# A change to a kernel

A Trainium2 kernel in Tile. Each change is traced through the code before it is run; then its result is given, and at the end why.

## The inputs

From the reference program:

~~~python
D_MODEL = 1024
BATCH = 1
SEQ = 512
DEPTH = 1
CHUNK = 64
Q_BLOCK = 128
EPS = 1e-6
D_FF = 2816
N_MOD = 9
GDN_HEADS = 4
GDN_DK = 128
GDN_DV = 128
CONV_K = 4
MLA_HEADS = 4
MLA_NOPE = 128
MLA_ROPE = 64
MLA_V = 128
MLA_Q_LORA = 384
MLA_KV_LORA = 256
ROPE_BASE = 10000.0
GDN_WIDTH = GDN_HEADS * GDN_DV
MLA_WIDTH = MLA_HEADS * MLA_V
MIX_WIDTH = GDN_WIDTH + MLA_WIDTH
IN_SPLITS = (GDN_HEADS * GDN_DK,
             GDN_HEADS * GDN_DK,
             GDN_WIDTH,
             GDN_WIDTH,
             GDN_HEADS,
             GDN_HEADS,
             MLA_Q_LORA,
             MLA_KV_LORA,
             MLA_ROPE)
N_IN = sum(IN_SPLITS)
IN_OFFSETS = tuple(int(o) for o in np.cumsum(IN_SPLITS)[:-1])
kernel_name = "hybrid_gdn_mla_macaron_adaln_block"
~~~

The reference program's inputs, by name, type and shape:

~~~text
x: float32 [1, 512, 1024]
c: float32 [1, 1024]
positions: int32 [1, 512]
w_ada: float32 [1, 1024, 9216]
b_ada: float32 [1, 9216]
ffn1_w_in: float32 [1, 1024, 5632]
ffn1_w_out: float32 [1, 2816, 1024]
w_in: float32 [1, 1024, 2760]
gdn_conv_w: float32 [1, 4, 1536]
gdn_a_log: float32 [1, 4]
gdn_dt_bias: float32 [1, 4]
gdn_norm_w: float32 [1, 128]
mla_q_norm_w: float32 [1, 384]
mla_w_uq: float32 [1, 384, 768]
mla_kv_norm_w: float32 [1, 256]
mla_w_ukv: float32 [1, 256, 1024]
qkn_q_nope: float32 [1, 128]
qkn_q_rope: float32 [1, 64]
qkn_k_nope: float32 [1, 128]
qkn_k_rope: float32 [1, 64]
mla_out_norm_w: float32 [1, 128]
w_out: float32 [1, 1024, 1024]
ffn2_w_in: float32 [1, 1024, 5632]
ffn2_w_out: float32 [1, 2816, 1024]
~~~

## The kernel

This version passes the check below. Parts that the changes do not touch are left out, as marked.

~~~python
import math
from contextlib import contextmanager
import numpy as np
import concourse.bass as bass
import concourse.tile as tile
from concourse import mybir
from concourse.masks import make_identity
from concourse._compat import with_exitstack
F32 = mybir.dt.float32
F32R = mybir.dt.float32r
I32 = mybir.dt.int32
AF = mybir.ActivationFunctionType
ALU = mybir.AluOpType
AX = mybir.AxisListType
P = 128
NT = 512
D = 1024
KT = D // P
# ... lines 19 to 22 left out
HALF = NT // 2
# ... lines 24 to 26 left out
SUMMED = (5, 7)
STEPS = {0: "up0", 1: "up1", 3: "s2", 4: "s3", 6: "s1", 9: "s4", 12: "gate1"}
def drain(*gens):
    gens = list(gens)
    while gens:
        for g in list(gens):
            if next(g, "end") == "end":
# ... lines 34 to 41 left out
class Side:
# ... lines 43 to 46 left out
    def step(self, n=1):
        for _ in range(n):
            while len(self.open) < self.wide and self.todo:
                self.open.append(self.todo.pop(0))
# ... lines 51 to 53 left out
            if next(self.open[self.at], "end") == "end":
                self.open.pop(self.at)
# ... lines 56 to 60 left out
class Rates:
    def __init__(self, sides, rates):
        self.sides, self.rates, self.at = sides, rates, 0
    def step(self, n=1):
        self.at += n
        for side, r in zip(self.sides, self.rates):
            side.step(int(self.at * r + .01) - int((self.at - n) * r + .01))
class Block:
    def __init__(self, ctx, tc, ins, out):
# ... lines 70 to 72 left out
        self.wp = ctx.enter_context(tc.tile_pool(name="wp", bufs=4))
# ... lines 74 to 84 left out
    def slot(self, dt=F32, s="s", late=False):
        pool = self.slots if not (late and self.late) else self.late
        return pool.tile([P, NT], dt, tag="slot", name=self.name(s))
# ... lines 88 to 96 left out
    def load(self, dst, src):
        return self.nc.sync.dma_start(dst, src)
    @contextmanager
    def traced(self):
# ... lines 101 to 103 left out
        found += every[next(k for k in reversed(range(len(every))) if every[k] is last) + 1:]
    def follow(self, ins, name):
        self.tc.add_manual_dep(ins, name, mybir.DependencyInfo(
            mybir.DependencyClass.NoSync, mybir.DependencyReason.DATA), reason="issue order")
    @contextmanager
    def in_order(self):
        with self.traced() as block:
            yield
        self.ends = {}
        for i in block:
            if i.engine in self.ends:
                self.follow(i, self.ends[i.engine])
            self.ends[i.engine] = i.name
    @contextmanager
    def matmuls_in_order(self, after=None):
# ... lines 119 to 128 left out
    def behind(self):
        ends = self.ends
        with self.traced() as block:
            yield
        for i in block:
            if i.engine in ends:
                self.follow(i, ends[i.engine])
# ... lines 136 to 156 left out
    def split_w(self, raw, hi, lo, dma=False):
        self.nc.scalar.copy(hi, raw)
        if dma:
            self.nc.scalar.activation(lo, raw, AF.Copy, scale=-1.0)
            self.nc.gpsimd.dma_start(lo.bitcast(F32), raw, accum_op=ALU.add)
            return
        self.nc.vector.tensor_tensor(out=lo, in0=raw, in1=hi.bitcast(F32), op=ALU.subtract)
# ... lines 164 to 166 left out
    def unit(self, src, kts=8, dma=False):
        raw, hi, lo = self.w_tiles()
        self.load(raw[:, :kts, :], src.rearrange("(k p) f -> p k f", p=P))
        self.split_w(raw[:, :kts, :], hi[:, :kts, :], lo[:, :kts, :], dma)
        return hi, lo
    def unit_wide(self, src, dma=False):
        raw, hi, lo = self.w_tiles()
        self.load(raw.rearrange("p (k e) f -> p k (e f)", k=4), src.rearrange("(k p) f -> p k f", p=P))
        self.split_w(raw, hi, lo, dma)
        half = lambda w, e: w.rearrange("p (k e) f -> p k e f", k=4)[:, :, e, :]
        return [(half(hi, e), half(lo, e)) for e in range(2)]
    def unit_krab(self):
        w = self.ins["w_in"][0]
        raw, hi, lo = self.w_tiles()
        self.nc.gpsimd.memset(raw[:, :, 72:], 0.0)
        self.load(raw[:, :, 0:64], w[:, 2696:2760].rearrange("(k p) f -> p k f", p=P))
        self.load(raw[:, :, 64:72], w[:, 2048:2056].rearrange("(k p) f -> p k f", p=P))
        self.split_w(raw, hi, lo)
        return hi, lo
    def plan_units(self):
        ins = self.ins
        cols = lambda w, c, dma=False: self.specs.append(lambda: self.unit(w[:, c:c + P], dma=dma))
# ... lines 189 to 195 left out
        self.specs.append(self.unit_krab)
# ... lines 197 to 200 left out
        for r in (4, 0):
            for t in range(0, KT, 2):
                self.specs.append(lambda r=r, t=t: self.unit_wide(ins["w_out"][0][r * P:(r + 4) * P, t * P:(t + 2) * P]))
        up(ins["ffn2_w_in"][0], 0, 2, True)
    def prefetch(self, n):
        while len(self.ready) < n and self.specs:
            self.ready.append(self.specs.pop(0)())
# ... lines 208 to 213 left out
    def next_unit(self, ahead=1):
        self.prefetch(1 + ahead)
        return self.ready.pop(0)
    def mm3(self, out, wh, wl, xh, xl, start, stop):
        mm = self.nc.tensor.matmul
        mm(out, wh, xh, start=start, stop=False)
        mm(out, wh, xl, start=False, stop=False)
        mm(out, wl, xh, start=False, stop=stop)
    def dense(self, p, unit, xs, ts=slice(0, NT), k0=0, k1=KT, last=KT - 1, off=0):
        hi, lo = unit
        for k in range(k0, k1):
            xh, xl = xs[k + off]
            self.mm3(p[:, ts], hi[:, k, :], lo[:, k, :], xh[:, ts], xl[:, ts], k + off == 0, k + off == last)
    def setup(self):
        nc, ins = self.nc, self.ins
        self.vecs = self.slot(s="vecs")[:, :P]
        self.load(self.vecs[72:80, :], ins["c"].rearrange("o (t p) -> (o t) p", p=P))
        self.load(self.vecs[0:72, :], ins["b_ada"].rearrange("o (t p) -> (o t) p", p=P))
        xd = ins["x"][0]
        self.xtok = [[self.slot(s="xt") for _ in range(2)] for _ in range(NB)]
        for b in range(NB):
            for j in range(2):
                self.load(self.xtok[b][j], xd[b * P:(b + 1) * P, j * NT:(j + 1) * NT])
        self.ident = self.const([P, P], s="ident")
        make_identity(nc, self.ident)
        self.ones = self.const([P, P], s="ones")
        nc.gpsimd.memset(self.ones, 1.0)
        self.mhalf = self.const([P, 16], s="mhalf")
        nc.gpsimd.memset(self.mhalf, -0.5)
        nc.scalar.activation(self.small(1, "warm"), self.ones[:, 0:1], AF.Silu)
    def phase0(self, tail):
        nc = self.nc
        xall = self.const([P, KT, NT], s="xT")
        self.xT = [xall[:, t, :] for t in range(KT)]
        ss = self.const([P, 2 * NB], s="ss")
        loads = [self.phase0_load(0), self.phase0_load(1)]
        pv = self.aux()
        nc.tensor.transpose(pv[:, :80], self.vecs[:80, :], self.ident[:80, :80])
        self.sc = self.const([P, 8], s="sc")
        nc.scalar.activation(self.sc, pv[:, 72:80], AF.Silu)
        self.vT = self.const([P, 72], s="vT")
        nc.vector.tensor_copy(self.vT, pv[:, :72])
        def raw(b, j):
            pt = self.aux()
            for t in range(4):
                nc.tensor.transpose(pt[:, t * P:(t + 1) * P], self.xtok[b][j][:, t * P:(t + 1) * P], self.ident)
            nc.vector.tensor_copy(xall[:, 4 * j:4 * j + 4, b * P:(b + 1) * P], pt.rearrange("p (t c) -> p t c", t=4))
        tiles = [(b, j) for b in range(NB) for j in range(2)]
        for b, j in tiles:
            nc.scalar.activation(self.slot(s="jk"), self.xtok[b][j], AF.Square, accum_out=ss[:, 2 * b + j:2 * b + j + 1])
        for i in (2, 0, 1, 3):
            raw(*tiles[i])
        v = self.small(NB, "v")
        nc.vector.tensor_reduce(out=v, in_=ss.rearrange("p (b j) -> p b j", j=2), axis=AX.X, op=ALU.add)
        r = self.rms_cols(v, NB, D)
        for i in (4, 5, 6):
            raw(*tiles[i])
        unread = self.aux()
        for _ in range(2):
            nc.tensor.matmul(unread, self.ident, self.xtok[0][0], start=True, stop=True)
        self.c1, self.c2 = self.const([P, KT], s="sh"), self.const([P, KT], s="s1")
        self.new_h()
        self.tm = [self.slot(s="tm") for _ in range(KT)]
        def columns(kt, sg, pg):
            k = slice(kt, kt + 1)
            sums = [pg[:, 256:257], pg[:, 257:258]]
            for m in range(2):
                part = sg[:, m * P:m * P + P]
                if kt in SUMMED:
                    nc.tensor.matmul(sums[m], part, self.ones[:, 0:1], start=True, stop=True)
                else:
                    nc.tensor.transpose(pg[:, 256 + m * P:256 + m * P + P], part, self.ident)
            if kt not in SUMMED:
                both = self.small(2, "cs")
                nc.vector.tensor_reduce(out=both, in_=pg[:, 256:].rearrange("p (m q r) -> p m q r", m=2, q=4)[:, :, :, 0],
                                        axis=AX.X, op=ALU.add)
                sums = [both[:, 0:1], both[:, 1:2]]
            nc.vector.tensor_tensor(out=self.c1[:, k], in0=sums[0], in1=self.vT[:, k], op=ALU.add)
            nc.vector.scalar_tensor_tensor(out=self.c2[:, k], in0=sums[1], scalar=1.0, in1=self.vT[:, 8 + kt:9 + kt],
                                           op0=ALU.add, op1=ALU.add)
        def high(kt):
# ... lines 295 to 307 stand in the diff
            nc.scalar.activation(hh, x, AF.Identity, scale=scale, bias=shift)
            nc.vector.tensor_scalar(out=m, in0=x, scalar1=scale, scalar2=None, op0=ALU.mult)
            if between:
                next(between)
            nc.vector.scalar_tensor_tensor(out=hl, in0=m, scalar=shift, in1=hh.bitcast(F32), op0=ALU.add, op1=ALU.subtract)
        xn = self.slot(s="xn")
        for b in range(NB):
            nc.vector.tensor_scalar(out=xn[:, b * P:(b + 1) * P], in0=self.xtok[b][0][:, :P], scalar1=r[:, b:b + 1],
                                    scalar2=None, op0=ALU.mult)
        dg = self.diag(r)
        cols = self.phase0_cols(0, loads[0][0])
        raw0, wh, wl = (x[:, :6, :] for x in loads[0][1])
        w = wh, wl
        nc.scalar.copy(wh, raw0)
        pt = self.aux()
        for b in range(NB):
            nc.tensor.transpose(pt[:, b * P:(b + 1) * P], xn[:, b * P:(b + 1) * P], self.ident)
        t, m = self.slot(s="hm"), self.tm[0]
        nc.vector.tensor_copy(t, pt)
        columns(0, *cols)
        hh, hl = self.h[0]
        nc.scalar.activation(hh, t, AF.Identity, scale=self.c2[:, 0:1], bias=self.c1[:, 0:1])
        nc.vector.tensor_scalar(out=m, in0=t, scalar1=self.c2[:, 0:1], scalar2=None, op0=ALU.mult)
        nc.vector.scalar_tensor_tensor(out=hl, in0=m, scalar=self.c1[:, 0:1], in1=hh.bitcast(F32), op0=ALU.add,
                                       op1=ALU.subtract)
# ... lines 333 to 386 stand in the diff
                    v.tensor_scalar(out=acc, in0=x, scalar1=sc, scalar2=None, op0=ALU.mult)
                else:
# ... lines 389 to 404 stand in the diff
        pg = self.aux()
        for q in range(4):
            for e in range(2):
                kc = 2 * q + e
                nc.tensor.matmul(pg[32 * q:32 * q + 32, :256], self.sc[:, kc:kc + 1].to_broadcast([P, 32]),
                                 a[:, kc], start=(e == 0), stop=(e == 1), tile_position=(0, 32 * q))
        sg = self.slot(s="sg")[:, :256]
        nc.scalar.copy(sg, pg[:, :256])
        return sg, pg
    def new_h(self):
        self.h = [(self.slot(F32R, "hh"), self.slot(F32R, "hl")) for _ in range(KT)]
    def rstd_diag(self, v):
        return self.diag(self.rms_cols(v, v.shape[1], D))
    def diag(self, r):
        nc = self.nc
        n = r.shape[1]
        dg = self.slot(s="dg")
        for i in range(n):
            nc.vector.tensor_scalar(out=dg[:, i * P:(i + 1) * P], in0=self.ident, scalar1=r[:, i:i + 1], scalar2=None,
                                    op0=ALU.mult)
        return dg
    def spread_diag(self, dg, n):
        nc = self.nc
        pr = self.aux()
        nc.tensor.matmul(pr[:, :n * P], self.ones, dg[:, :n * P], start=True, stop=True)
        rb = self.slot(s="rb")
        nc.scalar.copy(rb[:, :n * P], pr[:, :n * P])
        return rb
    def modulate(self, kts, ts, rb, scale, shift, kept=None):
        nc = self.nc
        w = ts.stop - ts.start
        def low(kt, t):
            hh, hl = self.h[kt]
            nc.vector.scalar_tensor_tensor(out=hl[:, ts], in0=t, scalar=shift[:, kt:kt + 1],
                                           in1=hh[:, ts].bitcast(F32), op0=ALU.add, op1=ALU.subtract)
        last = None
        for kt in kts:
            t = kept[kt][:, ts] if kept else self.slot(s="hm")[:, :w]
            nc.vector.scalar_tensor_tensor(out=t, in0=self.xT[kt][:, ts], scalar=scale[:, kt:kt + 1], in1=rb[:, :w],
                                           op0=ALU.mult, op1=ALU.mult)
            self.modulated = nc.scalar.activation(self.h[kt][0][:, ts], t, AF.Identity, bias=shift[:, kt:kt + 1]).ins.name
            if last:
                low(*last)
            last = (kt, t)
        low(*last)
    def square_in(self, t, ts, acc, pool=True):
        nc = self.nc
        w = ts.stop - ts.start
        if t == 0:
            nc.scalar.activation(acc[:, ts], self.xT[t][:, ts], AF.Square)
            return
        sq = self.slot(s="sq")
        self.squared = nc.scalar.activation(sq[:, :w], self.xT[t][:, ts], AF.Square).ins.name
        eng = nc.gpsimd if pool and w < NT and ts.start == 0 else nc.vector
        eng.tensor_tensor(out=acc[:, ts], in0=acc[:, ts], in1=sq[:, :w], op=ALU.add)
    def norm_half(self, half, acc, j, keep=False):
        ts = slice(half * HALF, half * HALF + HALF)
        dg = self.rstd_diag(self.colsum(acc[:, ts]))
        yield
        rb = self.spread_diag(dg, HALF // P)
        for k in range(0, KT, 2):
            self.modulate(range(k, k + 2), ts, rb, self.mod[j + 1], self.mod[j], self.tm if keep else None)
            yield
    def first_units(self, n, nb, lead, marks, before=None):
        units = [self.next_unit(ahead=0) for _ in range(n)]
        ps = [self.acc() for _ in range(n)]
        first = [(kt, i) for kt in range(KT) for i in range(lead)] + [(kt, i) for i in range(lead, n) for kt in range(KT)]
        mm = self.nc.tensor.matmul
        lag = 4
        def low(i, kt, ts):
            mm(ps[i][:, ts], units[i][1][:, kt, :], self.h[kt][0][:, ts], start=False, stop=kt == KT - 1)
        with self.matmuls_in_order(self.last_mm):
            ts = slice(0, HALF)
            for at, (kt, i) in enumerate(first):
                if i:
                    hi, (xh, xl) = units[i][0], self.h[kt]
                    mm(ps[i][:, ts], hi[:, kt, :], xh[:, ts], start=kt == 0, stop=False)
                    mm(ps[i][:, ts], hi[:, kt, :], xl[:, ts], start=False, stop=False)
                    if kt >= lag:
                        low(i, kt - lag, ts)
                    if kt == KT - 1:
                        for k in range(KT - lag, KT):
                            low(i, k, ts)
                else:
                    self.dense(ps[i], units[i], self.h, ts, kt, kt + 1)
                if at in marks:
                    next(nb, None)
# ... lines 492 to 494 left out
            for kt in range(KT):
# ... lines 496 to 510 left out
    def ada(self, groups, ahead, rest=4, early=0):
        nc = self.nc
        a1 = self.ins["w_ada"][0]
        steps = [(g, c, kc) for g in groups for c in g for kc in range(KT)]
        tiles, accs, waiting, loaded = {}, {}, [], 0
        def tile(i, s):
            return self.early.tile([P, NT], F32, tag="slot", name=self.name(s)) if i < early else self.slot(s=s)
        def load(to):
            nonlocal loaded
            for i in range(loaded, min(to, len(steps))):
                _, c, kc = steps[i]
                tiles[i] = tile(i, "ar")
                o = 2 * D + c * NT
                nc.gpsimd.dma_start(tiles[i], a1[kc * P:(kc + 1) * P, o:o + NT])
                loaded = i + 1
        load(ahead(0))
        yield
        for i, (g, c, kc) in enumerate(steps):
            a, sc = tiles.pop(i), self.sc[:, kc:kc + 1]
            if kc == 0:
                acc = accs[c] = tile(i + len(g) * KT, "aa")
# ... lines 532 to 534 left out
            load(i + ahead(i) + 1)
            if waiting and i >= waiting[0][0] and next(waiting[0][1], "end") == "end":
                waiting.pop(0)
            if (c, kc) == (g[-1], KT - 1):
                waiting.append((i + rest, self.ada_columns(g[0], [accs.pop(x) for x in g])))
# ... lines 540 to 585 left out
    def ffn1(self):
# ... lines 587 to 589 left out
        raws, split = {}, {}
# ... lines 591 to 594 left out
        def tail():
            for i in range(6, 10):
                raws[i] = self.raw_unit(w1, i)
            for i in (6, 7):
                drain(self.unit_split(raws, split, i))
        with self.in_order():
            with self.tc.tile_pool(name="p0", bufs=3) as self.p0:
# ... lines 602 to 607 left out
            close = self.ffn_pairs(w1, ins["ffn1_w_out"][0], lambda: self.mod[2], FIRST, raws, split, accs, side)
            last = self.tc.tile_pool(name="wx", bufs=3)
            leave = close(last.__enter__())
        with self.behind():
# ... lines 612 to 615 left out
    def raw_unit(self, w1, i):
        t = self.wp.tile([P, 8, P], F32, tag="wr", name=self.name("wr"))
        c = (i % 2) * DFF + (i // 2) * P
        self.load(t, w1[:, c:c + P].rearrange("(k p) f -> p k f", p=P))
        return t
    def unit_split(self, raws, split, i):
        hi, lo = (self.wp.tile([P, 8, P], F32R, tag=t, name=self.name(t)) for t in ("wh", "wl"))
        self.nc.scalar.copy(hi, raws[i])
        split[i] = hi, lo
        yield
        self.nc.vector.tensor_tensor(out=lo, in0=raws[i], in1=hi.bitcast(F32), op=ALU.subtract)
    def glu_steps(self, accs, f):
# ... lines 628 to 634 left out
        self.act.append((ah, al))
        yield
        nc.vector.tensor_tensor(out=al, in0=a, in1=ah.bitcast(F32), op=ALU.subtract)
    def staggered(self, steps):
        waiting = None
        for g in steps:
# ... lines 641 to 643 left out
            next(g, None)
            if waiting:
                next(waiting, None)
            waiting = g
        next(waiting, None)
    def store(self, t, blocks):
# ... lines 650 to 652 left out
        for i, b in enumerate(blocks):
            nc.tensor.transpose(p[:, i * P:(i + 1) * P], self.xT[t][:, b * P:(b + 1) * P], self.ident)
        o = self.slot(s="o")
        nc.scalar.copy(o[:, :n * P], p[:, :n * P])
        self.load(self.out[0][b0 * P:(b0 + n) * P, t * P:(t + 1) * P].rearrange("(b p) n -> p b n", p=P),
                  o[:, :n * P].rearrange("p (b n) -> p b n", b=n))
    def store_blocks(self, t):
        nc = self.nc
        o = self.slot(s="o")
        nc.vector.transpose(out=o, in_=self.xT[t])
        dst = self.out[0][:, t * P:(t + 1) * P].rearrange("(j a) n -> a j n", a=32)
        for i in range(0, P, 32):
            self.load(dst[:, :, i:i + 32], o[i:i + 32, :].rearrange("a (j b) -> a j b", b=32))
    def ffn2(self, nb):
        ins = self.ins
        w1 = ins["ffn2_w_in"][0]
        with self.tc.tile_pool(name="ws", bufs=1) as self.ws:
            ps = self.first_units(3, nb, 2, (8, 18, 15), self.modulated)
            with self.in_order():
                self.act = []
                self.new_sums(self.mod[6])
                close = self.ffn_pairs(w1, ins["ffn2_w_out"][0], lambda: self.mod[8], PLAIN, {},
                                       {3: self.next_unit(ahead=0)}, dict(enumerate(ps)))
        with self.tc.tile_pool(name="wx", bufs=3) as wx:
            with self.behind(), self.in_order():
# ... lines 678 to 682 left out
    def token_sums(self, k, which, late=False):
        nc, v = self.nc, self.nc.vector
        a, b = self.tm[k], self.tm[k + 4]
        lo, hi = slice(0, HALF), slice(HALF, NT)
# ... lines 687 to 702 left out
        for name, part in zip(names, (lo, hi)):
            self.T[name].append((fh[:, part], fl[:, part]))
# ... lines 705 to 707 left out
    def pair_tasks(self, w, f, base, add, room=None, side=None, early=False):
# ... lines 709 to 712 left out
        def tiles(names, tags, dt, bufs):
            for n, tag in zip(names, tags):
                r[n] = self.ws.tile([P, 2 * NT], dt, tag=tag, name=self.name(tag), bufs=bufs)
        def load():
            for n, c in (("g", f * P), ("u", DFF + f * P)):
                t = self.wp.tile([P, 8, P], F32, tag="wr", name=self.name("wr"))
                self.load(t, w[:, c:c + P].rearrange("(k p) f -> p k f", p=P))
                r[n] = flat(t)
        def sums():
# ... lines 722 to 728 left out
        def hi(name, src, part=slice(0, 2 * NT)):
            def go():
# ... lines 731 to 738 left out
                elif name == "y":
# ... lines 740 to 745 left out
        def lo(name, src, part=slice(0, 2 * NT)):
# ... lines 747 to 779 left out
        def act_low():
            al = self.slot(F32R, "al")
            v.tensor_tensor(out=al, in0=r["cc"], in1=r["ah"].bitcast(F32), op=ALU.subtract)
            self.act.append((r["ah"], al))
        r["do"] = dict(load=load, sums=sums, sums2=sums2)
        for n, src, part in (("u", "u", slice(0, 2 * NT)), ("x", "x", slice(0, 2 * NT)), ("y", "y", slice(0, 2 * NT)), ("g1", "g", B)):
            r["do"][n] = hi(n, src, part), lo(n, src, part)
        ahead = 2 if early else 0
        if side:
            before = ((-9 - ahead, load), (-6 - ahead, hi("u", "u")), (-5 - ahead, lo("u", "u")), (-4 - ahead, add_low),
                      (-5, sums), (-3, sums2), (-2, hi("x", "x")), (-1, lo("x", "x")), (-1, hi("y", "y")),
                      (0, lo("y", "y")), (0, hi("g1", "g", B)), (1, lo("g1", "g", B)))
        else:
            before = ((-11, load), (-7, sums), (-5, sums2), (-6, hi("u", "u")), (-4, lo("u", "u")), (-4, hi("x", "x")),
# ... lines 794 to 801 left out
    def product(self, r, what):
# ... lines 803 to 805 left out
        b = lambda k0, ts: [(self.h[k][0][:, ts], self.h[k][1][:, ts]) for k in range(k0, k0 + 4)]
# ... lines 807 to 811 left out
        mm, kw = self.nc.tensor.matmul, dict(skip_group_check=True)
        for k, (xh, xl) in enumerate(xs):
# ... lines 814 to 816 left out
            mm(out, wh, xh, start=start and k == 0, stop=False, **kw)
            mm(out, wh, xl, start=False, stop=False, **kw)
            mm(out, wl, xh, start=False, stop=stop and k == 3, **kw)
    def enter1(self, raws, split, products, glu, tick, side, w1):
        unit = lambda i: self.unit_split(raws, split, i)
        step = (side.step, 4)
        def load(i):
            raws[i] = self.raw_unit(w1, i)
        self.staggered([glu(0), (products, 6), unit(8), glu(1), (load, 10), unit(9), (products, 7), glu(2), (load, 11), step,
                        unit(10), (tick, -9), (products, 8), step, unit(11), glu(3), (tick, -6), (products, 9), step,
                        (tick, -4), (products, 10), step, (tick, -3), glu(4), (products, 11), step, glu(5)])
    def enter2(self, raws, split, products, glu, pairs, first, w1):
        do, do1 = pairs[0]["do"], pairs[1]["do"]
        unit = lambda i: self.unit_split(raws, split, i)
# ... lines 831 to 833 left out
        self.staggered([T(0), T(1), T(2), unit(4), glu(0), (products, 3), T(3), unit(5), (do["load"],), (products, 4), T(4),
                        glu(1), unit(6), T(5), (products, 5), of(do["sums"]), of(do["sums2"]), unit(7), (first[0],), T(6),
                        of(do["u"]), glu(2), (products, 6), of(do["x"]), (do1["load"],), T(7), of(do["y"]), of(tuple(first[1:])),
                        (products, 7), glu(3), of(do["g1"])])
    def ffn_pairs(self, w1, w2, gate, plain, raws, split, accs, side=None):
# ... lines 839 to 841 left out
        add = lambda at, go: tasks.setdefault(at, []).append(go)
# ... lines 843 to 849 left out
        def whole(g, f):
            def load(i):
                raws[i] = self.raw_unit(w1, i)
            for e in range(2):
                i, s, r = 2 * f + e, 8 * g + 4 * e, {}
                add(s - 9, lambda i=i: load(i))
                add(s - 4, lambda i=i, r=r: next(r.setdefault("g", self.unit_split(raws, split, i))))
                add(s - 3, lambda r=r: next(r["g"], None))
            r = {}
            tasks.setdefault(8 * g + 8, []).insert(0, lambda: next(r.setdefault("g", self.glu_steps(accs, f))))
            tasks.setdefault(8 * g + 9, []).insert(0, lambda: next(r["g"], None))
        def piece(g, f, o):
# ... lines 862 to 864 left out
            self.dense(accs[i], split[i], self.h, k0=k, k1=k + 2)
        for g, f in enumerate(grid):
            whole(g, f)
        if side:
            for i, k in enumerate((0, 4, 1, 5, 2, 6, 3, 7)):
                t = self.token_sums(k % 4, k // 4, True)
                for at in range(3):
                    add(5 * i + at, lambda t=t: next(t, None))
        def tick(to):
            for at in sorted(t for t in tasks if t <= to):
                for go in tasks.pop(at):
                    go()
        def finish(t, ts, p):
            nc.vector.scalar_tensor_tensor(out=self.xT[t][:, ts], in0=p[:, ts], scalar=gate()[:, t:t + 1],
                                           in1=self.xT[t][:, ts], op0=ALU.mult, op1=ALU.add)
        def down(k0, m, start, rate):
            r, first = {}, None
            def load(i):
                raw, hi, lo = self.w_tiles()
                self.load(raw.rearrange("p (k e) f -> p k (e f)", k=4),
                          w2[k0 * P:(k0 + m) * P, 2 * i * P:(2 * i + 2) * P].rearrange("(k p) f -> p k f", p=P))
                r[i] = raw, hi, lo
            def low(i):
                raw, hi, lo = r[i]
                nc.vector.tensor_tensor(out=lo, in0=raw, in1=hi.bitcast(F32), op=ALU.subtract)
            def k_step(t, k):
# ... lines 891 to 894 left out
                xh, xl = self.act[k0 + k]
                self.mm3(r["p"], half(hi), half(lo), xh, xl, k == 0, k == m - 1)
# ... lines 897 to 900 left out
            for i in range(KT // 2):
                s = at(2 * m * i)
                do = [lambda i=i: load(i), lambda i=i: nc.scalar.copy(r[i][1], r[i][0]), lambda i=i: low(i)]
                if s < 4 and not side:
                    first = do
                    continue
                for a, go in zip((8, 4, 3), do):
                    add(s - a, go)
            for t in range(KT):
                for k in range(m):
                    fill.setdefault(at(t * m + k), []).append(lambda t=t, k=k: k_step(t, k))
# ... lines 912 to 920 left out
        def products(i):
            accs[i] = self.aux() if i in ((6, 7) if side else (3,)) else self.acc()
            self.dense(accs[i], split[i], self.h)
        glu = lambda f: self.glu_steps(accs, f)
        if side:
            self.enter1(raws, split, products, glu, tick, side, w1)
        else:
            self.enter2(raws, split, products, glu, pairs, d0, w1)
        k0, m = 16, 6
        units, ends = {}, {}
        def unit_load(t):
            raw = self.wp.tile([P, 8, P], F32, tag="wr", name=self.name("wr"))[:, :m, :]
            self.load(raw, w2[k0 * P:(k0 + m) * P, t * P:(t + 1) * P].rearrange("(k p) f -> p k f", p=P))
            units[t] = [raw]
# ... lines 935 to 937 left out
        def unit_lo(t):
            raw, hi, lo = units[t]
            nc.vector.tensor_tensor(out=lo, in0=raw, in1=hi.bitcast(F32), op=ALU.subtract)
        def steps_of(t, a, b, ts=full):
            if t not in ends:
                ends[t] = self.aux() if t in ((3, 6, 7) if side else (3,)) else self.acc()
            self.dense(ends[t], units[t][1:], self.act[k0:], ts, a, b, m - 1)
# ... lines 945 to 951 left out
        for s in range(0, stop + 13):
            if s == begin - 7 and side:
                self.early_pool.__exit__(None, None, None)
                sums = self.tc.tile_pool(name="ws", bufs=1)
                self.ws = sums.__enter__()
# ... lines 957 to 962 left out
            for go in fill.pop(s, []):
# ... lines 964 to 971 left out
        if side:
            sums.__exit__(None, None, None)
            side.flush()
        first = (slice(0, HALF),) if side else ()
        def close(pool):
# ... lines 977 to 993 left out
            for t in range(4):
                ts = first[0] if first and t == 3 else full
                finish(t, ts, ends[t])
# ... lines 997 to 1002 left out
        def leave1():
            accum = self.accum
            halves = [slice(0, HALF), slice(HALF, NT)]
            with self.matmuls_in_order(self.ends[mybir.EngineType.PE]):
                for half, ts in enumerate(halves):
                    for t in range(4 - half, KT):
                        for k in (0, 3):
                            steps_of(t, k, k + 3, ts)
                            if half and (t, k) in ((3, 3), (5, 0), (5, 3)):
                                next(na, None)
                        finish(t, ts, ends[t])
                        self.square_in(t, ts, accum, False)
                        if not half and t in (4, KT - 1):
# ... lines 1016 to 1021 left out
        def leave2():
            for e in range(4):
                self.store_blocks(e)
            for t in range(4, KT - 1):
                steps_of(t, 0, m)
                finish(t, full, ends[t])
                if t < KT - 2:
                    self.store_blocks(t)
            t = KT - 1
            ends[t] = self.acc()
            for half in range(2):
                ts = slice(half * HALF, half * HALF + HALF)
                steps_of(t, 0, m, ts)
                finish(t, ts, ends[t])
# ... lines 1036 to 1043 left out
    def mixer_consts(self):
# ... lines 1045 to 1048 left out
        with self.tc.issue_after(self.loaded.ins):
            self.load(cw[:48, :], ins["gdn_conv_w"][0].rearrange("j (t p) -> (j t) p", p=P))
            self.load(pos_i, ins["positions"].rearrange("o (b p) -> (o b) p", p=P))
            row = 48
            self.vcol = {}
            for name, n in (("mla_q_norm_w", 3), ("mla_kv_norm_w", 2), ("gdn_norm_w", 1), ("qkn_q_nope", 1),
                            ("qkn_k_nope", 1), ("mla_out_norm_w", 1)):
                self.load(cw[row:row + n, :], ins[name].rearrange("o (t p) -> (o t) p", p=P))
# ... lines 1057 to 1059 left out
            for name, n in (("gdn_a_log", 4), ("gdn_dt_bias", 4), ("qkn_q_rope", 64), ("qkn_k_rope", 64)):
                self.load(vb[:, o:o + n], ins[name][0].partition_broadcast(P))
# ... lines 1062 to 1103 left out
    def masks(self):
# ... lines 1105 to 1108 left out
        self.emask = next(room)
# ... lines 1110 to 1112 left out
        self.triu = next(room)
# ... lines 1114 to 1116 left out
        pair = next(room)
# ... lines 1118 to 1133 left out
    def sincos(self, ang):
# ... lines 1135 to 1137 left out
        for bits in (9, 20, 32, 44):
            c = math.floor(rest * 2.0 ** bits) / 2.0 ** bits
            cs.append(c)
# ... lines 1141 to 1184 left out
    def split(self, src, nm):
        nc = self.nc
        hi, lo = self.slot(F32R, nm + "h"), self.slot(F32R, nm + "l")
        nc.scalar.copy(hi, src)
        nc.vector.tensor_tensor(out=lo, in0=src, in1=hi.bitcast(F32), op=ALU.subtract)
        return hi, lo
    def mul(self, out, a, b, eng=None):
        (eng or self.nc.vector).tensor_tensor(out=out, in0=a, in1=b, op=ALU.mult)
    def dense_units(self, n, side, steps, finish):
        for i in range(n):
            u, p = self.next_unit(), self.acc()
            for k in range(0, 8, 2):
                self.dense(p, u, self.h, k0=k, k1=k + 2)
                side.step(steps)
            finish(i, p)
    def latents(self, nb):
# ... lines 1201 to 1203 left out
        next(wq)
        next(wkv)
        ps = self.first_units(3, nb, 2, (7, 15, 14), self.modulated)
        def gather(ps):
            parts, acc = [], None
            for p in ps:
                parts.append(self.split(p, "lat"))
# ... lines 1211 to 1224 left out
        wq = next(wq)
        ps.append(self.proj())
        kp, acc = gather(ps)
        lkv = kp, self.rms_cols(self.colsum(acc), NB, 256)
        wkv = next(wkv)
        return lq, wq, lkv, wkv, s
    def lifts(self, lq, wq, lkv, wkv, s):
# ... lines 1232 to 1239 left out
        next(gates)
# ... lines 1241 to 1243 left out
    def up_weight(self, name, gain, kts, width):
        nc = self.nc
        w = self.ins[name][0]
        raws = [[self.slot(s="ur") for _ in range(kts)] for _ in range(2)]
        for g in range(2):
            for kt in range(kts):
                self.load(raws[g][kt][:, :width], w[kt * P:(kt + 1) * P, g * width:(g + 1) * width])
        yield
        out = []
        for g in range(2):
            parts = []
            for kt in range(kts):
                hi, lo = self.slot(F32R, "uh"), self.slot(F32R, "ul")
                gc = self.cwT[:, gain + kt:gain + kt + 1]
                raw = raws[g][kt][:, :width]
                nc.scalar.activation(hi[:, :width], raw, AF.Copy, scale=gc)
                nc.vector.scalar_tensor_tensor(out=lo[:, :width], in0=raw, scalar=gc, in1=hi[:, :width].bitcast(F32),
                                               op0=ALU.mult, op1=ALU.subtract)
                parts.append((hi, lo))
            out.append(parts)
        yield out
    def up_mm(self, parts, ws, width, b):
        p = self.acc()
        ts = slice(b * P, (b + 1) * P)
        for kt, (wh, wl) in enumerate(ws):
            xh, xl = parts[kt]
            self.mm3(p[:, :width], xh[:, ts], xl[:, ts], wh[:, :width], wl[:, :width], kt == 0, kt == len(parts) - 1)
# ... lines 1271 to 1282 left out
    def up_kv(self, lat, ws, gen):
# ... lines 1284 to 1286 left out
        for g in range(2):
            for b in range(NB):
# ... lines 1289 to 1293 left out
                if b % 2:
                    next(gen, None)
# ... lines 1296 to 1381 left out
    def squares(self, ft, keep=None):
        nc = self.nc
        ss = self.const([P, 16], s="l2")
        for p in range(NB):
# ... lines 1386 to 1388 left out
            if keep is not None:
                keep.append(self.slot(s="ktk"))
# ... lines 1391 to 1398 left out
        self.kt = []
# ... lines 1400 to 1424 left out
    def delta_a(self, kT):
        self.at = [self.slot(s="at") for _ in range(NB)]
        self.ed = []
        for h in range(4):
            self.ed.append(self.decay(h))
# ... lines 1430 to 1476 left out
    def inverse(self, p):
        nc = self.nc
        h4 = lambda x: x.rearrange("p (h d) -> p h d", h=4)
# ... lines 1480 to 1488 left out
        py = self.aux()
# ... lines 1490 to 1501 left out
        for j in range(0, P, 32):
            js = slice(j, j + 32)
            (nc.scalar.copy if j % 64 else nc.gpsimd.tensor_copy)(h4(un[js, :])[:, :, js], h4c(u[js, :]))
        yield
        py = self.aux()
# ... lines 1507 to 1522 left out
        for j in (0, 64):
            a = slice(j, j + 32)
            nc.vector.tensor_scalar(out=h4(un[a, :])[:, :, j + 32:j + 64], in0=h4c(pz[a, :P]), scalar1=-1.0,
# ... lines 1526 to 1534 left out
    def join(self):
        nc = self.nc
        h4 = lambda x: x.rearrange("p (h d) -> p h d", h=4)
        a, b = slice(0, 64), slice(64, P)
        over, prev = None, None
        for p in range(NB + 1):
# ... lines 1541 to 1545 left out
            for h in range(4):
                hs, first, last = slice(64 * h, 64 * h + 64), slice(h * P, h * P + 64), slice(h * P + 64, h * P + P)
                turn = []
                if p < NB:
                    turn.append(nc.tensor.matmul(py[b, hs], self.at[p][a, last], t[a, hs], start=True, stop=True,
                                                 tile_position=(0, 64)))
                if prev:
                    turn.append(nc.tensor.matmul(pz[a, hs], prev[1][b, hs], prev[0][b, last], start=True, stop=True,
# ... lines 1554 to 1558 left out
            if prev:
                nc.vector.tensor_scalar(out=h4(prev[0][a, :])[:, :, 64:],
# ... lines 1561 to 1567 left out
    def values(self, vT):
        h4 = lambda x: x.rearrange("p (h d) -> p h d", h=4)
        self.vb = []
        for p in range(NB):
            self.vb.append(self.slot(s="vb"))
            self.mul(h4(self.vb[p]), h4(self.token_major(vT, p)), self.bc(self.kn[:, 4 * p:4 * p + 4], 4))
            if p < NB - 1:
                self.mul(h4(self.kt[p]), h4(self.kt[p]), self.bc(self.kcd[:, 4 * p:4 * p + 4], 4))
# ... lines 1576 to 1585 left out
    def recur(self, p, kT):
        nc = self.nc
        h4 = lambda x: x.rearrange("p (h d) -> p h d", h=4)
# ... lines 1589 to 1594 left out
        else:
# ... lines 1596 to 1602 left out
            if not last:
                sg = self.slot(s="Sg")
                self.mul(h4(sg), h4(S), self.bc(self.gl[:, 4 * p:4 * p + 4], 4), nc.gpsimd)
# ... lines 1606 to 1660 left out
    def head_scale(self, o, r):
        on = self.slot(s="on")
        h4 = lambda x: x.rearrange("p (h d) -> p h d", h=4)
        self.mul(h4(on), h4(o), self.bc(r, 4))
# ... lines 1665 to 1672 left out
    def prep_q(self, q):
# ... lines 1674 to 1704 left out
        for g in range(2):
# ... lines 1706 to 1710 left out
            self.qrT.append(t)
# ... lines 1712 to 1717 left out
        for h in range(4):
            c = (h % 2) * 192
            self.qnT.append(self.head_tiles([q[b][h // 2][:, c:c + P] for b in range(NB)], self.gqn))
            yield
    def prep_k(self, kn):
# ... lines 1723 to 1751 left out
        for h in range(4):
            self.knT.append(self.head_tiles([kn[b][:, h * P:(h + 1) * P] for b in range(NB)], self.cwT[:, jk:jk + 1]))
# ... lines 1754 to 1771 left out
    def attend(self, i, g, v):
# ... lines 1773 to 1777 left out
        for p, h in zip(ps, heads):
# ... lines 1779 to 1786 left out
        for p, h in zip(ps, heads):
# ... lines 1788 to 1790 left out
            pr.append(self.slot(s="pr"))
# ... lines 1792 to 1808 left out
        for e, h in enumerate(heads):
# ... lines 1810 to 1812 left out
            if e:
                sq = self.slot(s="hn")
                nc.scalar.activation(sq[:, :2 * P], po[:, :2 * P], AF.Square)
                sums, ve = self.small(2, "as"), self.small(2, "va")
                cols = lambda x: x[:, 8 * g:8 * g + 8].rearrange("p (h b) -> p h b", h=2)[:, :, i]
                nc.vector.tensor_reduce(out=sums, in_=sq[:, :2 * P].rearrange("p (h d) -> p h d", h=2), axis=AX.X,
# ... lines 1819 to 1821 left out
                nc.vector.scalar_tensor_tensor(out=ve, in0=sums, scalar=1.0 / P, in1=ve, op0=ALU.mult, op1=ALU.add)
# ... lines 1823 to 1826 left out
        if self.left[g] == 0:
            ends = [self.attended(h, self.roots[:, 4 * h:4 * h + 4]) for h in heads]
            for e in ends:
                next(e)
            yield
            for _ in range(2):
                for e in ends:
                    next(e, None)
# ... lines 1835 to 1848 left out
    def mixer(self, nb):
# ... lines 1850 to 1858 left out
        def z_done(i, p):
            z = self.slot(s="z", late=True)
            nc.scalar.copy(z, p)
            self.zT.append(z)
        def conv_done(ct0, dst):
            def f(i, p):
                dst.append(self.conv(p, ct0 + i, dst is not kT))
# ... lines 1866 to 1926 left out
        with self.matmuls_in_order():
# ... lines 1928 to 1953 left out
            self.tm = [self.slot(s="tm") for _ in range(KT)]
# ... lines 1955 to 1957 left out
    def out_attended(self):
        nc = self.nc
        for t in range(KT):
# ... lines 1961 to 1963 left out
            for k in range(4):
                self.dense(p, u[t % 2], self.mixed[4:], k0=k, k1=k + 1, last=3)
                if k < 3:
                    yield
            nc.vector.scalar_tensor_tensor(out=self.xT[t], in0=p, scalar=self.mod[5][:, t:t + 1], in1=self.xT[t],
                                           op0=ALU.mult, op1=ALU.add)
            yield
    def out_half(self, half, accum, na=None):
# ... lines 1972 to 1975 left out
        for t in range(KT):
            if half == 0 and t % 2 == 0:
                self.wide.append(self.next_unit(ahead=1 if t < 6 else 0))
# ... lines 1979 to 1981 left out
            self.dense(p, self.wide[t // 2][t % 2], self.mixed, ts, k1=4, last=3)
            yield
            nc.vector.scalar_tensor_tensor(out=self.xT[t][:, ts], in0=p[:, ts], scalar=self.mod[5][:, t:t + 1],
                                           in1=self.xT[t][:, ts], op0=ALU.mult, op1=ALU.add)
            self.square_in(t, ts, accum)
            if na and t in (1, 2, 5):
                next(na, None)
# ... lines 1989 to 2015 left out
~~~

## The check

Each version is built for the chip and then run in the instruction-level simulator with its race detector on. The run must end, and the outputs must be finite and agree with the reference within bounds. A version can fail by a data race, a semaphore race, a deadlock, NaN or inf, wrong values, a read of memory that it has not written, or a refusal by the build. The simulator fills memory that was never written with NaN and refuses most reads of bytes that still belong to an earlier tile. Tile gives a tile its slot at its first write; tiles of one tag take their slots in the order in which the code first writes them, while other ready work may be reordered; a deadlock over slots is found when the kernel is built. The race detector takes semaphore waits and drains, with what follows from them, as order. Queue order serves between TensorE's matmuls and transposes, except in the row-tile case below; on another engine it does not order a compute instruction's write after an earlier compute instruction's read, whatever the distance. It also counts as data races, when nothing orders them, two engines on one PSUM bank and 32-partition quadrant, reads included; two matmuls from different row tiles of one tiling mode into one bank and quadrant; and two Pool instructions in which different Q7 cores both read or both write the same 16 partitions, the cores being counted from each operand's start partition. A wait on an engine's compute instruction covers its earlier compute instructions. Most reads of SBUF or PSUM bytes last written under another tensor's name are refused, padding included.

## Change 1, to the kernel above

~~~diff
--- before.py
+++ after.py
@@ -295,13 +295,12 @@
             raw, hi, lo = loads[kt][1]
             nc.scalar.copy(hi[:, :6, :], raw[:, :6, :])
             split[kt] = hi, lo
-            return raw, hi, lo
-        def low(raw, hi, lo):
+        def low(kt):
+            raw, hi, lo = loads[kt][1]
             nc.vector.tensor_tensor(out=lo[:, :6, :], in0=raw[:, :6, :], in1=hi[:, :6, :].bitcast(F32), op=ALU.subtract)
-        def normed(*kts):
-            for kt in kts:
-                self.xn[kt] = self.slot(s="xn")
-                nc.vector.tensor_tensor(out=self.xn[kt], in0=self.xT[kt], in1=rb, op=ALU.mult)
+        def normed(kt):
+            self.xn[kt] = self.slot(s="xn")
+            nc.vector.tensor_tensor(out=self.xn[kt], in0=self.xT[kt], in1=rb, op=ALU.mult)
         def modulated(kt, between):
             x, m, (hh, hl) = self.xn.pop(kt), self.tm[kt], self.h[kt]
             scale, shift = self.c2[:, kt:kt + 1], self.c1[:, kt:kt + 1]
@@ -333,54 +332,41 @@
         nc.vector.tensor_tensor(out=wl, in0=raw0, in1=wh.bitcast(F32), op=ALU.subtract)
         raw(*tiles[7])
         pu = [self.acc() for _ in range(3)] + [self.aux() for _ in range(3)]
-        split, sums, later, self.xn = {0: w}, {}, None, {}
+        split, sums, self.xn = {0: w}, {}, {}
+        does = dict(h=high, l=low, n=normed, s=lambda kt: next(sums[kt]))
+        order = ("h1 l1 h2 l2 n3", "n4 n5 h3 l3", "n6 n7 h4 l4", "h5 s5", "l5", "h6 l6 h7 s7", "l7")
         for kt in range(KT):
-            (hi, lo), (xh, xl) = split.pop(kt), self.h[kt]
             more = kt + 1 < KT
             if kt + 2 < KT:
-                loads.append(self.phase0_load(kt + 2))
+                loads.append(self.phase0_load(kt + 2, [x[1] for x in loads[kt + 1:]] if kt + 2 in SUMMED else [], kt + 3 in SUMMED))
+            (hi, lo), (xh, xl) = split.pop(kt), self.h[kt]
             if kt > 0 and more and kt + 1 not in SUMMED:
                 cols = self.phase0_cols(kt + 1, loads[kt + 1][0])
-            if kt + 2 in SUMMED:
-                sums[kt + 2] = self.summed(loads[kt + 2][0])
             for j in range(6):
                 nc.tensor.matmul(pu[j], hi[:, j, :], xh, start=kt == 0, stop=False)
             if kt == 0:
                 rb = self.spread_diag(dg, NB)
                 cols = self.phase0_cols(1, loads[1][0])
-                normed(1, 2)
+                normed(1)
+                normed(2)
             for j in range(6):
-                if j == (2 if kt == 0 else 0) and more:
+                if j == (2 if kt == 0 else 4 if kt + 1 in SUMMED else 0) and more:
+                    if kt + 2 in SUMMED:
+                        sums[kt + 2] = self.summed(loads[kt + 2][0], *((0, 1, 2) if kt == 3 else (0, 2, 3)))
+                        next(sums[kt + 2])
                     columns(kt + 1, *(next(sums[kt + 1]) if kt + 1 in SUMMED else cols))
-                    between = sums.get(kt + 2)
-                    modulated(kt + 1, between)
-                    if kt == 0:
-                        later = high(1)
-                    if later:
-                        low(*later)
-                        later = None
-                    if kt == 1:
-                        normed(4, 5)
-                    if kt + 2 < KT:
-                        later = high(kt + 2)
-                    if between:
-                        next(between)
-                    elif later:
-                        low(*later)
-                        later = None
-                    if kt == 0:
-                        normed(3)
-                    if kt == 2:
-                        normed(6, 7)
+                    modulated(kt + 1, sums.get(kt + 2))
+                    for do in order[kt].split():
+                        does[do[0]](int(do[1]))
                 if j == 1 and not more:
                     tail()
                 nc.tensor.matmul(pu[j], hi[:, j, :], xl, start=False, stop=False)
                 nc.tensor.matmul(pu[j], lo[:, j, :], xh, start=False, stop=kt == KT - 1)
         return pu
-    def summed(self, a):
+    def summed(self, a, *ends):
         v = self.nc.vector
         acc = self.slot(s="as")[:, :256]
-        for k0, k1 in ((0, 1), (1, 8)):
+        for k0, k1 in zip(ends, (*ends[1:], KT)):
             for kc in range(k0, k1):
                 sc, x = self.sc[:, kc:kc + 1], a[:, kc].rearrange("p m n -> p (m n)")
                 if kc == 0:
@@ -389,16 +375,21 @@
                     v.scalar_tensor_tensor(out=acc, in0=x, scalar=sc, in1=acc, op0=ALU.mult, op1=ALU.add)
             yield
         yield acc, self.aux()
-    def phase0_load(self, kt):
+    def phase0_load(self, kt, behind=(), later=False):
         a1, win = self.ins["w_ada"][0], self.ins["ffn1_w_in"][0]
         a = self.p0.tile([P, KT, 2, P], F32, tag="ar", name=self.name("ar"))
         w = self.w_tiles()
         def ada():
             for m in range(2):
                 self.load(a[:, :, m, :], a1[:, m * D + kt * P:m * D + (kt + 1) * P].rearrange("(k p) n -> p k n", p=P))
+        def weights(kt, w):
+            self.loaded = self.load(w[0][:, :6, :].rearrange("p (m j) f -> p m (j f)", m=2),
+                                    win[kt * P:(kt + 1) * P, :].rearrange("p (m f) -> p m f", m=2)[:, :, :384])
         ada()
-        self.loaded = self.load(w[0][:, :6, :].rearrange("p (m j) f -> p m (j f)", m=2),
-                  win[kt * P:(kt + 1) * P, :].rearrange("p (m f) -> p m f", m=2)[:, :, :384])
+        if behind:
+            weights(kt - 1, behind[-1])
+        if not later:
+            weights(kt, w)
         return a, w
     def phase0_cols(self, kt, a):
         nc = self.nc
~~~

### Trace

1. The diff by hunk.
 - Hunk 1: `high(kt)` returns nothing; `low(kt)` takes its tiles from `loads[kt][1]`; `normed` takes one index. Buffers: `raw`/`hi`/`lo` weight tiles, `xn` slots.
 - Hunk 2, setup: `sums` is a dict, `does` maps letters to calls, `order` has seven strings, run as `order[kt]`.
 - Hunk 2, loads: `phase0_load(kt + 2, behind, later)` gets a list of weight tiles and a flag.
 - Hunk 2, sums: `summed` is created inside the j loop with three ends; the trigger column j becomes 4 where kt+1 is in `SUMMED`.
 - `summed(a, *ends)`: three parts in place of two.
 - `phase0_load`: the weight DMA goes into `weights(kt, w)`, which may be postponed to the next call. Tags: `ar`, and the weight tiles.

2. Does the `summed` generator yield its tile and bank at the right call? For kt=3 the ends are (0, 1, 2), so `zip(ends, (*ends[1:], KT))` gives (0,1), (1,2), (2,8): three bare yields, then `acc, self.aux()`. The calls for index 5 are `next(sums[kt + 2])` at kt=3, `next(between)` in `modulated(4, ...)`, `s5` from `order[3]`, and `next(sums[5])` inside `columns(5, ...)` at kt=4. The fourth call receives the pair. For kt=5 the ends (0, 2, 3) give (0,2), (2,3), (3,8); index 7 advances at kt=5 thrice (`s7` being the third) and at kt=6 gives the pair. The counts fit. Within the first part kc == 0 writes `acc`, so the accumulate at kc=1 reads written bytes.

3. Does every `modulated(kt + 1, ...)` find its `xn`? `normed(1)`, `normed(2)` run at kt=0 before j=2; `n3` at kt=0, `n4 n5` at kt=1, `n6 n7` at kt=2. `self.xn.pop` takes 1 at kt=0, 2 at kt=1, up to 7 at kt=6. All are present.

4. Does `cols` exist where it is used? At kt=0 it is `phase0_cols(1, ...)`. At kt=1, 2, 3, 5 the top computes kt+1 = 2, 3, 4, 6. At kt=4 and 6 the sums pair is used in its place. Nothing stale is passed.

5. Does `split.pop(kt)` find its entry, and is `lo` written by then? Entry 0 is set; `h1 l1 h2 l2` at kt=0; `h3 l3` at kt=1; `h4 l4` at kt=2; `h5` at kt=3, `l5` at kt=4; `h6 l6 h7` at kt=5; `l7` at kt=6. Each index has both its calls in an iteration before its own matmuls. By name the dict is complete; whether `raw` is written is a separate matter.

6. When is each weight tile loaded? `loads` starts with indices 0 and 1, both with `later=False`, so each runs `weights(kt, w)`.
 - kt=0: `phase0_load(2, [], 3 in SUMMED)`; 3 is not in (5, 7), so raw 2 is loaded.
 - kt=1: `phase0_load(3, [], False)`, as 4 is not in the tuple; raw 3 is loaded.
 - kt=2: `phase0_load(4, [], True)`, as 5 is in the tuple. `behind` is empty, and `if not later:` skips `weights(4, w)`. Only `ada()` runs: raw 4 is not loaded here.
 - kt=3: 5 is in `SUMMED`; `loads[4:]` holds one entry, index 4. `ada()` for 5, then `weights(4, behind[-1])`, then `weights(5, w)`, as 6 is not in the tuple.
 - kt=4: `phase0_load(6, [], True)`: raw 6 is postponed.
 - kt=5: `loads[6:]` is index 6: `weights(6, ...)`, then `weights(7, w)`.

7. Does each `high` come after its load in trace order?
 - `h1`, `h2` at kt=0: raw 1 was loaded before the loop, raw 2 at the top of kt=0.
 - `h3` at kt=1: raw 3 was loaded at the top of kt=1.
 - `h4` at kt=2: the load of raw 4 is at the top of kt=3, one iteration later.
 - `h5` at kt=3, `h6` and `h7` at kt=5: all after their loads.
 So index 4 alone is out of order. The postponed index 6 has its `h6` moved to kt=5, beside its load, while `h4` stands in `order[2]`.

8. Could another line write raw 4 before `h4`? `high(4)` is `raw, hi, lo = loads[kt][1]` and `nc.scalar.copy(hi[:, :6, :], raw[:, :6, :])`; then `low(4)` reads the same `raw`. The tile is made by `w = self.w_tiles()` in `phase0_load(4)`. The body of `w_tiles` is left out, but its other users, such as `unit`, load `raw` themselves. In `phase0_load` the only writer of `w[0]` is the DMA in `weights`. No printed line writes raw 4 before kt=3.

9. Could scheduling repair the order? Tile derives dependencies from the order of accesses as traced: at `h4` there is no earlier write of raw 4, so the copy has no earlier load of raw 4 to wait for, and the DMA at kt=3 is a later write that follows the read. `split[4]` then holds hi and lo from bytes that are not the weights of row block 4, and the matmuls at kt=4 use them with no recomputation. The read is made with no write under that tile's name; whatever bytes stand there are unwritten or another tile's.

10. The remaining places. The `ar` pool has `bufs=3`: the `ada()` for 5 takes the fourth tile after a2, whose reads by `phase0_cols(2, ...)` stand at kt=1, so no wait on later code arises. `self.loaded` ends as the load of raw 7, set at kt=5, so the name stays defined. The trigger j=4 still lies before the end of the j loop, and the modulated h of kt+1 is first read in the next iteration.

11. Weighing. The one fault found is certain on every schedule: ScalarE's copy for `h4` in iteration kt=2 reads raw 4, whose only load is traced at kt=3. It should show as a refused read of bytes not written under that tile; a builder stop over a tile that has no slot at its read, or NaN downstream, is the less likely form. The forecast is a failure by a read of memory never written.

Verdict before the run: it reads memory that it has not written, or goes out of bounds (chance of passing: 3 in 100).

### Result

The version read memory that it had not written, or went out of bounds.

~~~text
RuntimeError: Attempt to read data for sbuf tensor wr108_383 (id: 92) accessed memory that's potentially conflicting with
  - wr17_109 (line 165, id: 22)
~~~

## Trying a fix

Steps 7 to 9 found this fault. `wr108_383` (id 92) is likely raw 4, read by `h4`; `wr17_109` (id 22), whose line 165 is left out, is likely raw 0, the earlier owner among four `wr` buffers. `h4 l4` must follow the load.

~~~diff
--- before.py
+++ after.py
@@ -335,5 +335,5 @@
         split, sums, self.xn = {0: w}, {}, {}
         does = dict(h=high, l=low, n=normed, s=lambda kt: next(sums[kt]))
-        order = ("h1 l1 h2 l2 n3", "n4 n5 h3 l3", "n6 n7 h4 l4", "h5 s5", "l5", "h6 l6 h7 s7", "l7")
+        order = ("h1 l1 h2 l2 n3", "n4 n5 h3 l3", "n6 n7", "h4 l4 h5 s5", "l5", "h6 l6 h7 s7", "l7")
         for kt in range(KT):
             more = kt + 1 < KT
~~~

Raw 4 is loaded at the top of kt=3, and `h4 l4` now run later in that iteration, before `split.pop(4)` at kt=4. The order mirrors `h6 l6 h7 s7`. No tile is added, and `wr`, `wh` and `wl` keep their order of first writes. ScalarE now waits for the postponed DMA, whose `ar` slot was last read at kt=1, so no cycle appears. What remains is a hidden fault over slots or PSUM banks in left-out code. Chance of passing: 88 in 100.

The patched version passed the check.

The patched version passed, which confirms the moved pair `h4 l4` as the cure; no chip ran it. The postponed load stays, but split 4 loses its place in kt=2. Index 6 needs no mending. That `wr108_383` is raw 4 and `wr17_109` is raw 0 stays likely only, because the body of `w_tiles` is left out; the late load of raw 4 stands in the printed lines. The forecast's "the postponed DMA, whose `ar` slot was last read at kt=1" is false: that DMA writes a weight tile; the `ar` slot belongs to `ada()` for 5.

## Why change 1 failed

The rule is the check's: most reads of bytes that still belong to an earlier tile are refused, and so was ScalarE's copy of raw 4. Before the change `phase0_load` issued the weight DMA at once, so every `high` came after its own load.

A chip would be harmed: by the code, the copy has no earlier load to wait for, so row block 4 would be multiplied by an older tile's bytes (not run).

The trace in hindsight. The forecast was right, and by the real cause. Steps 6 to 9 decided it, and the pass of the patched version bears them out. Step 10 miscounts: the `ar` tile for 5 is the third after a2, not the fourth, though with `bufs=3` it does reuse a2's slot and the conclusion stands. Step 8 rested partly on the unprinted body of `w_tiles`. Step 11 left open whether the failure would be a refused read, a builder stop or NaN; the message settles it as a refused read of another tile's bytes.

To carry over. When a change postpones a load to a later call, list for each index the iteration that now issues the load and the iteration that first reads the tile; here one of two postponed indices had its reader left an iteration early.
